# A change to a kernel

A Trainium2 kernel in Tile. Each change is traced through the code before it is run; then its result is given, and at the end why.

## The inputs

From the reference program:

~~~python
D_MODEL = 1024
BATCH = 1
SEQ = 512
DEPTH = 2
GRID_W = 64
CTX_LEN = 256
BRANCH = 256
MIX_WIDTH = 4 * BRANCH
CONV_K = 3
ATT_HEADS = 4
ATT_KV_HEADS = 2
HEAD_DIM = 64
ROPE_THETA = 10000.0
Q_BLOCK = 128
HG_HEADS = 4
HG_DK = BRANCH // HG_HEADS
HG_DV = BRANCH // HG_HEADS
HG_CHUNK = 64
FN_GROUPS = 4
FN_DIM = BRANCH // FN_GROUPS
EPS = 1e-6
IN_SPLITS = (256, 256, 256, 256,
             256, 128, 128, 256,
             256, 256, 256, 256, 256,
             256, 256)
IN_COLS = 3584
DEPTH_2 = 1
MEM_LEN = 256
ATTN_HEADS = 8
ATTN_KV_HEADS = 2
ATTN_HEAD_DIM = 64
ATTN_GROUP = ATTN_HEADS // ATTN_KV_HEADS
WINDOW = 128
ATTN_BLOCK = 128
DN_HEADS = 4
DN_HEAD_K = 128
DN_HEAD_V = 128
DN_CONV = 5
DN_CHUNK = 64
N_DIRS = 2
CROSS_HEADS = 4
CROSS_HEAD_DIM = D_MODEL // CROSS_HEADS
D_FF = -(-8 * D_MODEL // (3 * 256)) * 256
ATTN_WIDTH = ATTN_HEADS * ATTN_HEAD_DIM
DN_WIDTH = DN_HEADS * DN_HEAD_V
MIX_WIDTH_2 = ATTN_WIDTH + DN_WIDTH
_drawn_inputs = setup_inputs
def setup_inputs(seed=0):
    out = dict(first_inputs(seed))
    for name, value in second_inputs(seed + 1).items():
        if name != "x":
            out[name + "_2"] = value
    return out
def setup_inputs(seed=0):
    import zlib
    import numpy as np
    out = dict(_drawn_inputs(seed))
    spreads = {}
    factors = {'ctx': 6.41,
     'q_norm_g': 8.0,
     'k_norm_g': 8.0,
     'hgrn_lb': 4.22,
     'hgrn_norm_g': 2.711,
     'g_dn_out_2': 4.08,
     'attn_sink_2': 41.129,
     'g_mix_post_2': 3.407,
     'g_cross_pre_2': 4.478,
     'g_mem_2': 2.889,
     'g_cross_post_2': 12.92,
     'g_ffn_pre_2': 10.842,
     'g_ffn_post_2': 22.671}
    for name, (base, spread) in spreads.items():
        noise = np.random.default_rng([zlib.crc32(name.encode()), seed]).standard_normal(out[name].shape)
        drawn = base * np.exp(spread * noise) if base else spread * noise
        out[name] = __import__('jax').numpy.asarray(drawn.astype(out[name].dtype))
    for name, factor in factors.items():
        out[name] = (out[name] * factor).astype(out[name].dtype)
    return out
~~~

## The kernel

This version passes the check below. Parts that the changes do not touch are left out, as marked.

~~~python
from contextlib import ExitStack
from itertools import chain
import numpy as np
import concourse.bass as bass
import concourse.tile as tile
from concourse import mybir
F32 = mybir.dt.float32
F32R = mybir.dt.float32r
BF16 = mybir.dt.bfloat16
I32 = mybir.dt.int32
AF = mybir.ActivationFunctionType
ALU = mybir.AluOpType
AX = mybir.AxisListType
PSUM = bass.MemoryType.PSUM
DRAM = bass.MemoryType.DRAM
D = 1024
S = 512
CTX = 256
T = S + CTX
# ... lines 20 to 57 left out
        same = (s // (2 * h)) == (u // (2 * h))
        mk[lv, 0] = same & (s % (2 * h) < h) & (u % (2 * h) >= h)
        mk[lv, 1] = same & (s % (2 * h) >= h) & (u % (2 * h) < h)
    same = (s // 8) == (u // 8)
# ... lines 62 to 101 left out
    def tile(self, shape, dt, tag, **kw):
        return self.places[tag].pop(0)()
class K:
    order = ((0, 1), (2, 3))
    korder = (4, 5, 6, 7, 0, 1, 2, 3)
    def __init__(self, tc, I, out, dbg=None):
        self.tc, self.nc, self.I, self.out = tc, tc.nc, I, out
        self.dbg = dbg or (lambda name, ap: None)
        self.pool_lo = False
    def build(self):
        tc = self.tc
        with ExitStack() as es:
            self.cst = es.enter_context(tc.tile_pool(name="cst", bufs=1))
            self.wp = es.enter_context(tc.tile_pool(name="wp", bufs=2))
# ... lines 116 to 120 left out
            self.ps = es.enter_context(tc.tile_pool(name="ps", bufs=2, space=PSUM, reuse_waits="tile"))
            self.part1()
            with tc.tile_pool(name="ps2", bufs=2, space=PSUM, reuse_waits="tile") as self.ps_s:
                self.part2()
    def psum(self, tag, shape, name=None):
        w = int(np.prod(shape[1:]))
        full, bufs = (1024, self.scbufs) if tag == "sc" else (512, 2)
        t = (self.ps if tag in ("mm", "tr") else self.ps_s).tile([128, full], F32, tag=tag, name=name or tag, bufs=bufs)
        v = t[: shape[0], :w]
        if len(shape) == 3:
            v = v.rearrange("p (a b) -> p a b", b=shape[2])
        elif len(shape) == 4:
            v = v.rearrange("p (a b c) -> p a b c", b=shape[2], c=shape[3])
        elif len(shape) == 5:
            v = v.rearrange("p (a b c d) -> p a b c d", b=shape[2], c=shape[3], d=shape[4])
        return v
    def mm3(self, out, ah, al, bh, bl, start, stop):
        mm = self.nc.tensor.matmul
        mm(out, ah, bh, start=start, stop=False)
        mm(out, ah, bl, start=False, stop=False)
        mm(out, al, bh, start=False, stop=stop)
    def split(self, src, hi, lo, eng=None):
        self.nc.scalar.activation(hi, src, AF.Copy)
        (eng or self.nc.vector).tensor_tensor(lo, src, hi.bitcast(F32), ALU.subtract)
    def load_early(self):
        nc, cst, I = self.nc, self.cst, self.I
        early = cst.tile([128, 256], F32, name="early")
        nc.scalar.dma_start(early, I["p_early"])
        self.ident, rows = early[:, :128], early[:, 128:]
        self.mhalf = cst.tile([128, 32], F32, name="mhalf")
        nc.vector.memset(self.mhalf, -0.5)
        cps = self.psum("sm", [128, 128])
# ... lines 153 to 177 left out
    def load_late(self, tp):
        nc, cst, I = self.nc, self.cst, self.I
# ... lines 180 to 185 left out
        cps = self.psum("sm", [128, 128])
# ... lines 187 to 201 left out
    def wraw(self, srcs, kk, cols):
        t = self.wp.tile([128, kk, cols], F32, tag="raw", name="raw", bufs=2)
        for c0, ap in srcs:
            n = int(np.prod(ap.shape[1:]))
            dst = t[:, :, c0:c0 + n]
            if len(ap.shape) == 3:
                for b in range(ap.shape[1]):
                    w = ap.shape[2]
                    self.nc.sync.dma_start(
                        dst[:, :, b * w:(b + 1) * w], ap[:, b, :].rearrange("(k p) c -> p k c", p=128)
                    )
            else:
                self.nc.sync.dma_start(dst, ap.rearrange("(k p) c -> p k c", p=128))
        return t
    def wsplit(self, raw_view):
        shp = list(raw_view.shape)
        cols = int(np.prod(shp[2:]))
        per = 512 // cols if 512 % cols == 0 else 2
        out = []
        for k0 in range(0, shp[1], per):
            n = min(per, shp[1] - k0)
            src = raw_view[:, k0:k0 + n]
            hi, lo = (self.wp.tile([128, 512], F32R, tag=t, name=t, bufs=2 * self.wbufs)[:, :n * cols] for t in ("wh", "wl"))
            f = lambda t: t.rearrange("p (k c) -> p k c", k=n)
            if len(shp) == 4:
                v = lambda t: t.rearrange("p (k a b) -> p k a b", k=n, a=shp[2])
            else:
                v = f
            self.split(src, v(hi), v(lo), self.nc.gpsimd if self.pool_lo else None)
            out += [(f(hi)[:, k], f(lo)[:, k]) for k in range(n)]
        return out
# ... lines 233 to 240 left out
        tr = self.psum("tr", [128, 4, 128])
# ... lines 242 to 253 left out
    def mod_first(self, mp, side):
# ... lines 255 to 258 left out
        def load(k):
            raw = mp.tile([128, 2048], F32, tag="mraw", name="mraw", bufs=5)
# ... lines 261 to 263 left out
        for k in range(8):
            raw = raws[k]
# ... lines 266 to 280 left out
        for _ in side:
# ... lines 282 to 284 left out
    def mod_rest(self):
        nc, w = self.nc, self.I["w_mod"]
        self.gd_ = [self.dr.tile([2, 1024], F32, tag=f"gate{l}", name=f"gate{l}") for l in range(2)]
        def gates(l):
            acc = self.mp.tile([128, 512], F32, tag="macc", name="macc", bufs=2)
            self.mod_rows(acc, l, 2048, 2)
            for k2 in range(4):
                raw = self.wp.tile([128, 2, 1024], F32, tag="raw", name="raw", bufs=2)
# ... lines 293 to 309 left out
        for k in range(8):
            raw = self.wp.tile([128, 2048], F32, tag="raw", name="raw", bufs=2)
# ... lines 312 to 347 left out
                t = pool.tile([128, w], F32, tag="xt", name="xt", bufs=3)
# ... lines 349 to 358 left out
    def lat_gemm(self, us, tags):
        ps = [self.psum(t, [128, 512], "gl") for t in tags]
# ... lines 361 to 376 left out
    def unit_cp(self, srcs, perm=False):
        raw = self.wraw(srcs, 8, 256)
        if not perm:
            return [self.wsplit(raw[:, :, 128 * j:128 * j + 128]) for j in range(2)]
        rv = raw.rearrange("p k (h g d) -> p k g h d", h=2, g=2)
        return [self.wsplit(rv[:, :, g]) for g in range(2)]
# ... lines 383 to 386 left out
    def part1(self):
        tc, nc, I = self.tc, self.nc, self.I
        with ExitStack() as es:
            self.mp = es.enter_context(tc.tile_pool(name="mp", bufs=1))
# ... lines 391 to 402 left out
    def start(self, sp):
        nc, I = self.nc, self.I
        A, B = self.mod_first(sp, self.start_ctx(sp))
        self.xh, self.xl = self.xt_tiles(True)
        sl = slice(S, T)
        for k in range(8):
            t = self.xc[:, k]
            nc.vector.tensor_scalar(t, t, A[:, 1, k:k + 1], B[:, 1, k:k + 1], ALU.mult, ALU.add)
            self.split(t, self.xh[k][:, sl], self.xl[k][:, sl], nc.gpsimd if k % 3 == 1 else None)
        for i0 in (0, 2):
            xs = [self.rowscale(self.xrows[i], sp) for i in (i0, i0 + 1)]
            self.to_xT(xs, (i0, i0 + 1), self.xh, self.xl, A[:, 0], B[:, 0], sp)
    def start_ctx(self, sp):
        nc, I = self.nc, self.I
        self.xc = sp.tile([128, 8, CTX], F32, tag="xc", name="xc", bufs=1)
        xs = []
        for i in range(2):
            h = sp.tile([128, 1024], F32, tag="h", name="h", bufs=6)
            nc.sync.dma_start(h, I["ctx"][0, 128 * i:128 * i + 128, :])
            xs.append(h)
        yield
        for h in xs:
            self.rowscale(h, sp)
        for k in range(8):
            tr = self.psum(("mm", "tr")[k % 2], [128, 256])
            for i in range(2):
                nc.tensor.transpose(tr[:, 128 * i:128 * i + 128], xs[i][:, 128 * k:128 * k + 128], self.ident)
# ... lines 430 to 433 left out
            yield
    def layer(self, l):
        tc, nc, I = self.tc, self.nc, self.I
# ... lines 437 to 442 left out
        n = T if need else S
        with tc.tile_pool(name="yh", bufs=1, reuse_waits="tile") as self.yhp:
            with self.psum_pool(2), tc.tile_pool(name="at", bufs=2, reuse_waits="tile") as ap:
                self.attention(l, w_in, need, ap)
                early = [self.split_y(self.yhp, k, n) for k in self.korder[:3]]
                if l:
                    self.mkp = ap
                    for _ in range(4):
                        next(self.mem)
            with self.psum_pool(), tc.tile_pool(name="ow", bufs=2, reuse_waits="tile") as op:
                self.out_proj(l, need, early, op)
    def split_z(self, z, pr):
        zh, zl = zip(*z)
# ... lines 456 to 462 stand in the diff
        lo = self.mp.tile([128, T], F32R, tag="y", name="yl", bufs=9)
        self.split(self.y[k][:, :n], h, lo[:, :n], self.nc.gpsimd if k % 3 == 2 else None)
        return h, lo
    def gemm_rows(self, ps, yh, yl, wu, i, h, start, stop):
        sl = slice(128 * i, 128 * i + 128)
        for k in range(4):
            self.mm3(ps, yh[4 * h + k][:, sl], yl[4 * h + k][:, sl], *wu[k], start and k == 0, stop and k == 3)
    def out_raw(self, l, c, h):
        nc = self.nc
        w = self.I["w_out"][l][:, 512 * c:512 * c + 512]
        raw = self.wp.tile([128, 4, 512], F32, tag="raw", name="raw", bufs=2)
        if h:
            nc.sync.dma_start(raw[:, 0:2], w[0:256].rearrange("(k p) c -> p k c", p=128))
            for v in range(2):
                nc.sync.dma_start(raw[64 * v:64 * v + 64, 2:4], w[256 + 128 * v:384 + 128 * v].rearrange("(g d) c -> d g c", d=64))
        else:
            nc.sync.dma_start(raw, w[512:1024].rearrange("(k p) c -> p k c", p=128))
        return raw
    def out_proj(self, l, need, early, op):
        nc, I = self.nc, self.I
        gd = self.gd_[l]
        ys = early + [self.split_y(op, k, T if need else S) for k in self.korder[len(early):]]
        yh, yl = zip(*ys)
        gt = []
        for s in range(2 if need else 1):
            g = op.tile([128, 1024], F32, tag="gt", name="gt")
            nc.sync.dma_start(g, gd[s:s + 1, :].to_broadcast([128, 1024]))
            gt.append(g)
        if l:
            fg = op.tile([128, 1024], F32, tag="gt", name="fg")
            nc.sync.dma_start(fg, I["final_g"][None, :].to_broadcast([128, 1024]))
        xh, xl = self.xt_tiles(need)
        units = iter([(c, hf) for _ in range(2) for c in range(2) for hf in range(2)])
        split = lambda: self.wsplit(self.out_raw(l, *u)) if (u := next(units, None)) else None
        w = split()
        for grp in (((4, 5), (0, 1)), ((2, 3),)) if need else (((0, 1),), ((2, 3),)):
            hs, ss = {}, {}
            order = [i for pr in grp for i in pr]
            for i in order:
                h = op.tile([128, 1024], F32, tag="hn", name="hn", bufs=4)
                if l:
                    src = self.hd[0][128 * i:128 * i + 128, :]
                else:
                    src = I["ctx"][0, 128 * (i - 4):128 * (i - 4) + 128, :] if i >= 4 else I["x"][0, 128 * i:128 * i + 128, :]
                nc.sync.dma_start(h, src)
                hs[i] = h
                ss[i] = op.tile([128, 8], F32, tag="ss", name="ss", bufs=6)
            for c in range(2):
                cs = slice(512 * c, 512 * c + 512)
                tags = [("mm", "sm")[n // 2 ^ c] for n in range(4)]
                ps = {i: self.psum(t, [128, 512], "wo") for i, t in zip(order, tags)}
                for hf in range(2):
                    for i in order:
                        self.gemm_rows(ps[i], yh, yl, w, i, hf, hf == 0, hf == 1)
                    w = split()
                for i in order:
                    t = op.tile([128, 512], F32, tag="t", name="t", bufs=3)
                    nc.vector.tensor_tensor(t, ps[i], gt[1 if i >= 4 else 0][:, cs], ALU.mult)
# ... lines 521 to 548 left out
        self.xh, self.xl = xh, xl
    def memkv(self, mk):
        nc, I = self.nc, self.I
# ... lines 552 to 579 left out
        for c in range(4):
            raw = self.wraw([(0, w[:, 1024 + 256 * c:1280 + 256 * c])], 8, 256)
            u = self.wsplit(raw)
            for i in range(2):
                p = self.psum("mm", [128, 256])
                for k in range(8):
                    sl = slice(128 * i, 128 * i + 128)
# ... lines 587 to 591 left out
    def tp_panel(self, src):
        raw = self.wraw([(0, src)], 8, 256)
        w = self.wsplit(raw)
        for i in range(6):
            ps = self.psum("mm", [128, 256], "tp")
            sl = slice(128 * i, 128 * i + 128)
# ... lines 598 to 602 left out
    def hgrn(self, l, w_in, need, hp):
# ... lines 604 to 611 left out
        qs = [None, None]
# ... lines 613 to 662 left out
    def hgrn_pair(self, l, j, kk, lf, q, ivt, need, nt, hp):
# ... lines 664 to 675 left out
        for d in range(2):
            St = hp.tile([128, 64, 24], F32, tag="S", name="S")
# ... lines 678 to 681 left out
            for (c0, n) in ((512, 256), (0, 512)):
                out = need or c0 == 0
                sl = slice(c0, c0 + n)
# ... lines 685 to 805 left out
        on = big[:, :768].rearrange("p (i h v) -> p i h v", i=6, h=2)
# ... lines 807 to 824 left out
    def gate(self, tiles, w, need, perm=False):
# ... lines 826 to 830 left out
    def attention(self, l, w_in, need, ap):
# ... lines 832 to 835 left out
        for i, ps in self.tp_panel(w_in[:, 1280:1536]):
# ... lines 837 to 850 left out
        for g in range(2):
            q2.append(ap.tile([128, T], F32, tag="aq2", name="aq2"))
# ... lines 853 to 855 left out
            if g == 0:
                kT = ap.tile([128, T], F32, tag="P", name="kT", bufs=2)
# ... lines 858 to 878 left out
        kh, qs = [], {}
# ... lines 880 to 887 left out
                t = ap.tile([128, 128 * nq], F32R, tag="qs", name="qs", bufs=4)
# ... lines 889 to 897 left out
        for i in ((4, 5) if need else ()) + (0, 1, 2, 3):
            k0, nk = (0, 6) if i < 4 else (4, 2)
            for g in range(2):
                PTs = []
                for h in range(2):
                    hs = slice(64 * h, 64 * h + 64)
# ... lines 904 to 915 left out
                    P = ap.tile([128, T], F32, tag="P", name="P", bufs=2)
# ... lines 917 to 938 left out
        for _ in other:
            pass
    def fourier_tabs(self, need, ap):
        nc, I = self.nc, self.I
# ... lines 943 to 952 left out
    def fourier(self, l, w_in, need, tabs, ap):
        nc, I = self.nc, self.I
# ... lines 955 to 961 left out
        for j in range(2):
            for (c0, n) in self.segs(need):
# ... lines 964 to 974 left out
                ab = ap.tile([128, 2, 256], F32, tag="fab", name="fab", bufs=1)
# ... lines 976 to 982 left out
                ps = []
# ... lines 984 to 1028 left out
    def part2(self):
        tc, nc, I = self.tc, self.nc, self.I
        with tc.tile_pool(name="mk", bufs=1, reuse_waits="tile") as mk:
# ... lines 1032 to 1035 left out
        with tc.tile_pool(name="yq", bufs=1, reuse_waits="tile") as self.ypool:
            self.order = ((1, 2), (0, 3))
            self.mix(self.ypool)
        with tc.tile_pool(name="co", bufs=8, reuse_waits="tile") as co:
            yh = [co.tile([128, S], F32R, tag="oh", name="oh") for _ in range(8)]
            yl = [co.tile([128, S], F32R, tag="ol", name="ol") for _ in range(8)]
            with tc.tile_pool(name="ca", bufs=2, reuse_waits="tile") as cp:
# ... lines 1043 to 1045 left out
            with tc.tile_pool(name="o3", bufs=2, reuse_waits="tile") as op:
                raw = lambda c, h: self.wraw([(0, w[512 * h:512 * h + 512, 512 * c:512 * c + 512])], 4, 512)
# ... lines 1048 to 1057 left out
    def mix_raw(self, c, h):
        nc = self.nc
        w = self.I["w_out_2"][0][:, 512 * c:512 * c + 512]
        raw = self.wp.tile([128, 4, 512], F32, tag="raw", name="raw", bufs=2)
        if h:
            nc.sync.dma_start(raw, w[512:1024].rearrange("(k p) c -> p k c", p=128))
        else:
            for v in range(2):
                nc.sync.dma_start(raw[64 * v:64 * v + 64], w[256 * v:256 * v + 256].rearrange("(g d) c -> d g c", d=64))
        return raw
    def pair_gemm(self, ys, rawf, halves, alone=False):
        units = iter([(c, hf) for _ in self.order for c in range(2) for hf in halves])
        split = lambda: self.wsplit(rawf(*u)) if (u := next(units, None)) else None
        u = split()
        for n, pr in enumerate(self.order):
            for c in range(2):
                ps = {i: self.psum(("mm", "s")[c], [128, 512], "rg") for i in pr}
                for hf in halves:
                    for j, i in enumerate(pr):
                        self.gemm_rows(ps[i], *ys[n], u, j if alone else i, hf, hf == halves[0], hf == halves[1])
                    u = split()
                yield ps
    def rows_gemm(self, prods, gain, xi, xo, gpre, op):
        nc = self.nc
        g = op.tile([128, 1024], F32, tag="pg", name="pg", bufs=1)
        nc.sync.dma_start(g, gain.to_broadcast([128, 1024]))
        self.xh, self.xl = self.xt_tiles()
        gp = ROWS[gpre]
        for pr in self.order:
# ... lines 1087 to 1093 left out
            for c in range(2):
                ps = next(prods)
                cs = slice(512 * c, 512 * c + 512)
                for i in pr:
                    junk = op.tile([128, 512], F32, tag="junk", name="junk", bufs=2)
                    nc.scalar.activation(junk, ps[i], AF.Square, accum_out=st[i][:, c:c + 1])
                    nc.vector.tensor_tensor(rows[i][:, cs], ps[i], g[:, cs], ALU.mult)
            for i in pr:
                self.post(rows[i], xin[i], st[i], xo, i)
            self.to_xT([xin[i] for i in pr], pr, self.xh, self.xl, self.col[:, gp:gp + 8], None, op)
# ... lines 1104 to 1110 left out
        self.rpow(st[:, 7:8], st[:, 6:7], 1.0 / D, EPS, 1)
        nc.vector.tensor_scalar(x, r, st[:, 7:8], None, ALU.mult)
    def cp512(self, w):
        p = self.psum("mm", [128, 512])
        for k in range(8):
            self.mm3(p, *w[k], self.xh[k], self.xl[k], k == 0, k == 7)
        return p
# ... lines 1118 to 1128 stand in the diff
        self.next_unit = next_unit
# ... lines 1130 to 1192 stand in the diff
    def mix_out(self, wa, dp):
        z = dp.tile([128, 8, 2, 256], F32R, tag="LT", name="z", bufs=1)
        ys = [self.split_z([(z[:, k, 0], z[:, k, 1]) for k in range(8)], self.order[0])]
        prods = self.pair_gemm(ys, self.mix_raw, (1, 0), True)
        first = [next(prods) for _ in range(2)]
        z = [dp.tile([128, 2, 256], F32R, tag=f"cp{g}{h}", name="z") for g in range(2) for h in range(4)]
        ys.append(self.split_z([(t[:, 0], t[:, 1]) for t in z], self.order[1]))
# ... lines 1200 to 1202 left out
            def f():
                if tag not in parts:
                    parts[tag] = dp.tile([128, n, 1024], F32, tag=tag, name="ro", bufs=1)
                return parts[tag][:, j]
            return f
        op = Slots(pg=[new(wa, "rp2", 1024)], junk=[lambda: dp.tile([128, 512], F32, tag="acc", name="junk", bufs=2)] * 8,
                   rows=[new(dp, "M64", 1024), new(dp, "M6", 1024), part("LT", 0, 4), part("LT", 1, 4)],
# ... lines 1210 to 1215 stand in the diff
                p = self.psum("mm", [128, 512])
                for k in range(8):
# ... lines 1218 to 1228 stand in the diff
        pi_ = dp.tile([128, S, 2], I32, tag="LT", name="pos", bufs=1)
        p32 = I["positions_2"].bitcast(I32)
        nc.scalar.dma_start(pi_.rearrange("p s t -> p (s t)"), p32.to_broadcast([128, 2 * S]))
        a = wa.tile([128, S], F32, tag="rt", name="ra", bufs=2)
        n = wa.tile([128, S], F32, tag="rt", name="rn", bufs=2)
        nc.vector.tensor_copy(a, pi_[:, :, 0])
        nc.vector.tensor_scalar(a, a, self.invf[:, 0:1], None, ALU.mult)
        magic = 12582912.0
        nc.vector.tensor_scalar(n, a, float(np.float32(0.5 / np.pi)), magic, ALU.mult, ALU.add)
        nc.vector.tensor_scalar(n, n, -magic, None, ALU.add)
        rest = 2 * np.pi
        for _ in range(4):
            e = np.floor(np.log2(rest)) - 7
            cc = float(np.floor(rest / 2.0 ** e) * 2.0 ** e)
            rest -= cc
            nc.vector.scalar_tensor_tensor(a, n, -cc, a, ALU.mult, ALU.add)
        lim = 3.1415925
        nc.vector.tensor_scalar(a, a, lim, -lim, ALU.min, ALU.max)
        nc.scalar.activation(self.rp2[:, 1], a, AF.Sin, scale=self.invf[:, 1:2])
        nc.vector.tensor_scalar(n, a, -1.0, None, ALU.mult)
        nc.vector.tensor_tensor(a, a, n, ALU.max)
        nc.vector.tensor_scalar(a, a, -1.0, float(np.float32(np.pi / 2)), ALU.mult, ALU.add)
        nc.scalar.activation(self.rp2[:, 0], a, AF.Sin)
    def rotate(self, x, wa):
        nc = self.nc
        t = wa.tile([128, S], F32, tag="rt", name="rt", bufs=2)
        for a in range(4):
            b = a ^ 1
            nc.scalar.dma_start(t[32 * a:32 * a + 32], x[32 * b:32 * b + 32])
        nc.vector.tensor_tensor(t, t, self.rp2[:, 1], ALU.mult)
        nc.vector.tensor_tensor(x, x, self.rp2[:, 0], ALU.mult)
        nc.vector.tensor_tensor(x, x, t, ALU.add)
    def window_split(self, aq, ak):
        nc = self.nc
        half = [slice(0, 64), slice(64, 128)]
        kx = [self.xp.tile([128, S], F32R, tag="xl", name="kx") for _ in range(3)]
        qx = {}
        for n in range(2):
            a, b = half[n], half[1 - n]
            nc.scalar.activation(kx[n][a], ak[a], AF.Copy)
            nc.vector.tensor_copy(kx[n][b], kx[n][a].bitcast(F32))
            nc.vector.tensor_tensor(kx[2][a], ak[a], kx[n][a].bitcast(F32), ALU.subtract)
        for g in range(4):
            for n in range(2):
                a, b = half[n], half[1 - n]
                qx[g, n] = t = self.xp.tile([128, S], F32R, tag="xh", name="qx")
                nc.scalar.activation(t[a], aq[g][a], AF.Copy)
                nc.vector.tensor_tensor(t[b], aq[g][a], t[a].bitcast(F32), ALU.subtract)
        return qx, kx
    def window(self, qx, kx, V, wa):
        nc = self.nc
        nsk = wa.tile([128, 8], F32, tag="nsk", name="nsk", bufs=1)
        nc.vector.tensor_scalar(nsk, self.bc[:, 16:24], -1.0, None, ALU.mult)
        for i in (1, 2, 0, 3):
            b0, b1 = max(0, i - 1), min(3, i + 1)
            nk = b1 - b0 + 1
            for g in range(4):
                PTs = []
                for n in range(2):
                    hs = slice(64 * n, 64 * n + 64)
                    hd = 4 * n + g
                    s_ = self.psum("s", [128, 128 * nk])
                    masks = [(0, 0)] * (b0 < i) + [(nk - 1, 1)] * (b1 > i)
                    qi = qx[g, n][:, 128 * i:128 * i + 128]
                    ks = slice(128 * b0, 128 * b0 + 128 * nk)
                    nc.tensor.matmul(s_, qi, kx[n][:, ks], start=True, stop=False)
                    nc.tensor.matmul(s_, qi[hs], kx[2][hs, ks], start=False, stop=not masks)
                    for mi, (kb, m) in enumerate(masks):
                        nc.tensor.matmul(s_[:, 128 * kb:128 * kb + 128], self.identb, self.wmask[:, m],
                                         start=False, stop=mi == len(masks) - 1)
                    st = wa.tile([128, 8], F32, tag="st", name="st", bufs=8)
                    nc.vector.tensor_reduce(st[:, 0:1], s_, AX.X, ALU.max)
                    nc.vector.tensor_scalar(st[:, 1:2], st[:, 0:1], -0.125, nsk[:, hd:hd + 1], ALU.mult, ALU.min)
                    P = wa.tile([128, 512], F32, tag="aq", name="P", bufs=4)[:, :128 * nk]
                    nc.scalar.activation(P, s_, AF.Exp, scale=0.125, bias=st[:, 1:2], accum_out=st[:, 2:3])
                    nc.scalar.activation(st[:, 3:4], self.bc[:, 16 + hd:17 + hd], AF.Exp, bias=st[:, 1:2])
                    nc.vector.tensor_tensor(st[:, 4:5], st[:, 2:3], st[:, 3:4], ALU.add)
                    nc.vector.reciprocal(st[:, 5:6], st[:, 4:5])
                    nc.vector.tensor_scalar(P, P, st[:, 5:6], None, ALU.mult)
                    tr = self.psum("tr", [128, 128 * nk])
                    for ii in range(nk):
                        nc.tensor.transpose(tr[:, 128 * ii:128 * ii + 128], P[:, 128 * ii:128 * ii + 128], self.ident)
                    PT = wa.tile([128, 384], F32, tag="PT", name="PT", bufs=4)[:, :128 * nk]
                    nc.scalar.activation(PT, tr, AF.Copy)
                    PTs.append(PT)
                o = self.psum("tr", [128, 128])
                for n in range(2):
                    hs = slice(64 * n, 64 * n + 64)
                    for kb in range(nk):
                        nc.tensor.matmul(o[hs], V[:, b0 + kb, hs], PTs[n][:, 128 * kb:128 * kb + 128],
                                         start=(kb == 0), stop=(kb == nk - 1))
                nc.scalar.activation(self.y[g][:, 128 * i:128 * i + 128], o, AF.Copy)
                yield
    def dn_gates(self, ab, dp):
        nc = self.nc
        f = lambda nm: dp.tile([128, 32], F32, tag=nm, name=nm)
        v3 = lambda t: t.rearrange("p (e i) -> p e i", i=4)
        x, e, t, r, g = f("dx"), f("de_"), f("dt"), f("drr"), f("dg")
        self.beta, self.gc, self.E = f("beta"), f("gc"), f("E")
        nc.scalar.activation(self.beta, ab[:, 8:16].rearrange("p e i -> p (e i)"), AF.Sigmoid)
        nc.vector.tensor_tensor(v3(x), ab[:, 0:8], self.bc[:, 8:16, None].to_broadcast([128, 8, 4]), ALU.add)
        nc.vector.tensor_scalar(t, x, -1.0, None, ALU.mult)
        nc.vector.tensor_tensor(t, x, t, ALU.min)
        nc.scalar.activation(e, t, AF.Exp)
        nc.vector.tensor_scalar(t, e, 2.0, None, ALU.add)
        nc.vector.reciprocal(t, t)
        nc.vector.tensor_tensor(e, e, t, ALU.mult)
        nc.vector.tensor_tensor(t, e, e, ALU.mult)
        nc.vector.tensor_scalar(r, t, 1.0 / 17, 1.0 / 15, ALU.mult, ALU.add)
        for k in (13, 11, 9, 7, 5, 3, 1):
            nc.vector.tensor_tensor(r, r, t, ALU.mult)
            nc.vector.tensor_scalar(r, r, 1.0 / k, None, ALU.add)
        nc.vector.tensor_tensor(r, r, e, ALU.mult)
        nc.vector.tensor_scalar(x, x, 0.0, None, ALU.max)
        nc.vector.scalar_tensor_tensor(x, r, 2.0, x, ALU.mult, ALU.add)
        al = dp.tile([128, 8], F32, tag="al", name="al")
        nc.scalar.activation(al, self.bc[:, 0:8], AF.Exp)
        nc.vector.scalar_tensor_tensor(v3(g), v3(x), -1.0, al[:, :, None].to_broadcast([128, 8, 4]), ALU.mult, ALU.mult)
        cs = self.psum("sm", [128, 2, 16])
        for d in range(2):
            nc.tensor.matmul(cs[:, d], self.tri[:, d], g[:, 16 * d:16 * d + 16], start=True, stop=True)
        nc.vector.tensor_copy(self.gc, cs.rearrange("p d e -> p (d e)"))
        nc.scalar.activation(self.E, self.gc, AF.Exp)
        tr = self.psum("sm", [32, 128])
        nc.tensor.transpose(tr, self.gc, self.ident)
        gr = dp.tile([32, 128], F32, tag="gr", name="gr")
        nc.vector.tensor_copy(gr, tr)
# ... lines 1356 to 1372 stand in the diff
                    pad = dp.tile([128, 516], F32, tag="pad", name="pad", bufs=2)
                    nc.gpsimd.memset(pad[:, 0:2], 0.0)
                    nc.gpsimd.memset(pad[:, 514:516], 0.0)
                    ps = self.cp512(u)
                    if hh:
                        self.next_unit()
                    nc.scalar.activation(pad[:, 2:514], ps, AF.Copy)
                    acc = dp.tile([128, S], F32, tag="acc", name="acc", bufs=2)
                    for t in (2, 0, 1, 3, 4):
                        cw = self.col2[:, 12 * t + a:12 * t + a + 1]
                        if t == 2:
                            nc.scalar.activation(acc, ps, AF.Copy, scale=cw)
                        else:
                            nc.vector.scalar_tensor_tensor(acc, pad[:, t:t + 512], cw, acc, ALU.mult, ALU.add)
                    if grp == 2:
                        x = acc
                    else:
                        x = dp.tile([128, S], F32, tag=f"cp{grp}{h}", name="cp")
                    nc.scalar.activation(x, acc, AF.Silu)
                    if grp:
# ... lines 1393 to 1413 stand in the diff
                    else:
                        sq = dp.tile([128, S], F32, tag="acc", name="sq", bufs=2)
                        nc.scalar.activation(sq, x, AF.Square)
                        sp = self.psum("sm", [128, 4])
                        for i in range(4):
                            nc.tensor.matmul(sp[:, i:i + 1], sq[:, 128 * i:128 * i + 128], self.tri[:, 0, 127:128],
# ... lines 1420 to 1429 stand in the diff
        r0 = 16 * d + 4 * h
        for j, t in enumerate(gb):
            nc.sync.dma_start(t, self.gd[r0 + 2 * j:r0 + 2 * j + 2, :].rearrange("i t -> (i t)")[None, :].to_broadcast([128, 256]))
        return gb
    def decay(self, h, d, gb):
        nc = self.nc
        out = [gb[i // 2][:, 128 * (i % 2):128 * (i % 2) + 128] for i in range(4)]
        r0 = 16 * d + 4 * h
        last = 127 if d == 0 else 0
        for j, t in enumerate(gb):
            nc.vector.tensor_copy(self.glb[:, r0 + 2 * j:r0 + 2 * j + 2], t[:, last::128])
# ... lines 1441 to 1444 left out
    def dn_lower(self, k, Ds, dp):
        nc = self.nc
        ud = self.dr.tile([32, 4096], F32, tag="ud", name="ud")
        nd = self.dr.tile([32, 4096], F32, tag="nd", name="nd")
        rows = lambda t: t.rearrange("e (p t) -> p e t", t=32)
        blocks = lambda t: t.rearrange("e (a c) -> (e a) c", a=4)
        Lc = dp.tile([128, 2, 4, 4, 32], F32, tag="M64", name="Lc")
# ... lines 1452 to 1457 stand in the diff
                sl = slice(128 * i, 128 * i + 128)
                nc.tensor.matmul(G[:, i], k[h][:, sl], k[h][:, sl], start=True, stop=True)
            for d in range(2):
                self.decay(h, d, Ds[h, d])
                for i in range(4):
                    nc.vector.scalar_tensor_tensor(LT[:, d, i], G[:, i], self.bs[:, d, 4 * h + i:4 * h + i + 1], Ds[h, d][i // 2][:, 128 * (i % 2):128 * (i % 2) + 128],
                                                   ALU.mult, ALU.mult)
            l1 = l1s[:, h]
            for a in range(4):
                qs = slice(32 * a, 32 * a + 32)
                nc.scalar.activation(Lc[qs, 0, h], LT[qs, 0, :, qs], AF.Copy, scale=-1.0)
                nc.scalar.activation(l1[qs].rearrange("p (i t) -> p i t", i=4), LT[qs, 1, :, qs], AF.Copy, scale=-1.0)
            nc.vector.transpose(Lc[:, 1, h].rearrange("p i t -> p (i t)"), l1)
        nc.sync.dma_start(rows(ud), Lc.rearrange("p d h i t -> p (d h i) t"))
        U = dp.tile([128, 1056], F32, tag="M64", name="U")
        nc.sync.dma_start(U[:, :1024], blocks(ud))
        nc.vector.memset(U[:, 0:1024:33], 1.0)
        V = U.rearrange("p (b r) -> p b r", r=528)[:, :, :512].rearrange("p b (s t) -> p b s t", t=32)
        for i in range(1, 16):
            tmp = dp.tile([128, 512], F32, tag="X2", name="tmp")[:, :2 * i * i].rearrange("p (b j k) -> p b j k", b=2, j=i)
            nc.vector.tensor_tensor(tmp, V[:, :, 0:i, 0:i], V[:, :, 0:i, i:i + 1].rearrange("p b k o -> p b o k")
                                    .to_broadcast([128, 2, i, i]), ALU.mult)
            nc.vector.tensor_reduce(V[:, :, 0:i, i:i + 1].rearrange("p b j o -> p b (j o)"), tmp, AX.X, ALU.add)
        W = U[:, :1024].rearrange("p (s t) -> p s t", t=32)
        X = dp.tile([128, 16, 16], F32, tag="gb", name="X")
        for j in range(0, 16, 2):
            tmp = dp.tile([128, 512], F32, tag="X2", name="tmp")[:, :32 * (16 - j)].rearrange("p (s t k) -> p s t k", s=2, t=16)
            nc.vector.tensor_tensor(tmp, W[:, j:j + 2, j:16][:, :, None, :].to_broadcast([128, 2, 16, 16 - j]),
                                    W[:, j:16, 16:32].rearrange("p k t -> p t k")[:, None].to_broadcast([128, 2, 16, 16 - j]), ALU.mult)
            nc.vector.tensor_reduce(X[:, j:j + 2], tmp, AX.X, ALU.add)
        for j in range(0, 16, 2):
            tmp = dp.tile([128, 512], F32, tag="X2", name="tmp")[:, :32 * (j + 2)].rearrange("p (s t k) -> p s t k", s=16, t=2)
            nc.vector.tensor_tensor(tmp, X[:, :, :j + 2][:, :, None, :].to_broadcast([128, 16, 2, j + 2]),
                                    W[:, 16:18 + j, 16 + j:18 + j].rearrange("p k t -> p t k")[:, None].to_broadcast([128, 16, 2, j + 2]), ALU.mult)
            nc.vector.tensor_reduce(W[:, :16, 16 + j:18 + j], tmp, AX.X, ALU.add)
        nc.sync.dma_start(blocks(nd), U[:, :1024])
        C = dp.tile([128, 2, 16, 32], F32, tag="M64", name="C")
        nc.sync.dma_start(C.rearrange("p d u t -> p (d u) t"), rows(nd))
        return LTa, C
    def dn_qk(self, q, k, AT):
        nc = self.nc
        for h in range(4):
            QK = self.psum("sm", [128, 4, 128])
            for i in range(4):
                sl = slice(128 * i, 128 * i + 128)
                nc.tensor.matmul(QK[:, i], k[h][:, sl], q[h][:, sl], start=True, stop=True)
            for d in range(2):
                for j, t in enumerate(AT[h, d]):
                    nc.vector.tensor_tensor(t, t, QK[:, 2 * j:2 * j + 2].rearrange("p i t -> p (i t)"), ALU.mult)
            yield
    def dn_solve(self, q, k, kT, vT, MTa, AT, dp):
        nc = self.nc
        MT = {(d, h): MTa[:, d, 4 * h:4 * h + 4] for d in range(2) for h in range(4)}
        glb = self.glb
        gl = dp.tile([128, 32], F32, tag="gl", name="gl")
        nc.scalar.activation(gl, glb, AF.Exp)
# ... lines 1514 to 1516 left out
        bs = self.bs.rearrange("p d e -> p (d e)")
        nE = dp.tile([128, 32], F32, tag="nE", name="nE")
        nc.vector.tensor_scalar(nE, self.E, -1.0, None, ALU.mult)
        o = dp.tile([128, 2, S], F32, tag="M6", name="o")
        o = [o[:, 0], o[:, 1], dp.tile([128, S], F32, tag="X2", name="o2"), self.ypool.tile([128, S], F32, tag="y", name="o3", bufs=9)]
        o = [t.rearrange("p (h v) -> p h v", h=4) for t in o]
        Sd = dp.tile([128, 2, 4, 128], F32, tag="M64", name="S")
# ... lines 1524 to 1539 left out
                    rt = dp.tile([128, 4, 128], F32, tag="pad", name="r0", bufs=2)
# ... lines 1541 to 1607 left out
        tr = self.psum("sm", [128, 4, 128])
# ... lines 1609 to 1613 left out
    def dn_inverse(self, LT, C, dp):
# ... lines 1615 to 1617 left out
        mm = nc.tensor.matmul
        M0 = dp.tile([128, S], F32, tag="pad", name="M0", bufs=2).rearrange("p (u t) -> p u t", t=32)
# ... lines 1620 to 1622 left out
        M64 = dp.tile([128, 16, 64], F32, tag="M6", name="M6")
# ... lines 1624 to 1634 left out
        X = dp.tile([128, 512], F32, tag="X2", name="X").rearrange("p (u t) -> p u t", t=32)
# ... lines 1636 to 1650 left out
        X2 = dp.tile([128, 16, 64], F32, tag="M64", name="X2")
# ... lines 1652 to 1667 left out
    def cross(self, cp, yh, yl):
        nc, I = self.nc, self.I
# ... lines 1670 to 1681 left out
        for h in range(4):
            PT = cp.tile([128, 2, 512], F32, tag="PT", name="PT", bufs=2)
            for i in range(4):
# ... lines 1685 to 1690 left out
                P = cp.tile([128, 256], F32, tag="P", name="P", bufs=3)
# ... lines 1692 to 1703 left out
    def ffn(self):
        tc, nc, I = self.tc, self.nc, self.I
# ... lines 1706 to 1708 left out
        with tc.tile_pool(name="fa", bufs=1, reuse_waits="tile") as fa:
            ah = [fa.tile([128, S], F32R, tag=f"ah{j}", name="ah") for j in range(nf)]
            al = [fa.tile([128, S], F32R, tag=f"al{j}", name="al") for j in range(nf)]
            with tc.tile_pool(name="ft", bufs=2, reuse_waits="tile") as ft:
# ... lines 1713 to 1720 left out
            with tc.tile_pool(name="fo", bufs=1, reuse_waits="tile") as fo:
# ... lines 1722 to 1728 left out
                for c in range(2):
                    cs = slice(512 * c, 512 * c + 512)
                    ps = [self.psum(("mm", "s", "tr", "sm")[2 * c + i // 2], [128, 512]) for i in range(4)]
                    for k0 in range(0, nf, 4):
                        kk = min(4, nf - k0)
                        raw = self.wraw([(0, wd[128 * k0:128 * (k0 + kk), cs])], kk, 512)
                        u = self.wsplit(raw)
                        for i in range(4):
                            sl = slice(128 * i, 128 * i + 128)
# ... lines 1738 to 1790 left out
~~~

## The check

Each version is built for the chip and then run in the instruction-level simulator with its race detector on. The run must end, and the outputs must be finite and agree with the reference within bounds. A version can fail by a data race, a semaphore race, a deadlock, NaN or inf, wrong values, a read of memory that it has not written, or a refusal by the build. The simulator fills memory that was never written with NaN and refuses most reads of bytes that still belong to an earlier tile. Tile gives a tile its slot at its first write; tiles of one tag take their slots in the order in which the code first writes them, while other ready work may be reordered; a deadlock over slots is found when the kernel is built.

## Change 1, to the kernel above

~~~diff
--- before.py
+++ after.py
@@ -456,7 +456,7 @@
         for k in (4, 5, 6, 7, 0, 1, 2, 3):
             src = pair(self.y[k], pr)
             v = (lambda t: t) if len(src.shape) == 2 else (lambda t: t.rearrange("p (a c) -> p a c", c=128))
-            self.split(src, v(zh[k]), v(zl[k]))
+            self.split(src, v(zh[k]), v(zl[k]), self.nc.gpsimd if k % 2 else None)
         return zh, zl
     def split_y(self, pool, k, n):
         h = pool.tile([128, n], F32R, tag="yh", name="yh", bufs=8 - 3 if pool is not self.yhp else 3)
@@ -1118,11 +1118,9 @@
     def mix(self, yp):
         tc, nc, I = self.tc, self.nc, self.I
         w = I["w_in_2"][0]
-        units = iter([lambda c=c: self.unit_cp([(0, w[:, c:c + 256])]) for c in range(1280, 2304, 256)]
-                     + [lambda c=c: self.unit_cp([(0, w[:, c:c + 256])]) for c in (768, 1024)]
-                     + [lambda: [self.wsplit(self.wraw([(0, w[:, 512:640])], 8, 128))]]
+        units = iter([lambda c=c: self.unit_cp([(0, w[:, c:c + 256])]) for c in (1280, 2304, 1536, 1792, 2048, 768, 1024)]
                      + [lambda c=c: self.unit_cp([(0, w[:, c:c + 128]), (128, w[:, c + 256:c + 384])], True) for c in (0, 128)]
-                     + [lambda c=c: self.unit_cp([(0, w[:, c:c + 256])]) for c in (2304, 2560)])
+                     + [lambda: self.unit_cp([(0, w[:, 2560:2816])])])
         self.ahead = []
         def next_unit():
             self.ahead.append(next(units, lambda: None)())
@@ -1130,63 +1128,78 @@
         self.y = [yp.tile([128, S], F32, tag="y", name="y", bufs=9) for k in range(8)]
         with tc.tile_pool(name="wa", bufs=2, reuse_waits="tile") as wa, \
                 tc.tile_pool(name="dn", bufs=1, reuse_waits="tile") as dp:
-            raw = self.wraw([(0, w[:, 640:768]), (128, w[:, 2816:2832])], 8, 144)
-            u = self.wsplit(raw)
-            V = wa.tile([128, 4, 128], F32, tag="V", name="V", bufs=1)
-            ab = dp.tile([128, 16, 4], F32, tag="ab", name="ab")
-            for i in range(4):
-                ps = self.psum("mm", [128, 144])
-                sl = slice(128 * i, 128 * i + 128)
+            next_unit()
+            Ds = {}
+            ak = wa.tile([128, S], F32, tag="ak", name="ak", bufs=1)
+            def panel():
+                raw = self.wraw([(0, w[:, 640:768]), (128, w[:, 2816:2832])], 8, 144), self.wraw([(0, w[:, 512:640])], 8, 128)
+                u = []
                 for k in range(8):
-                    self.mm3(ps, self.xh[k][:, sl], self.xl[k][:, sl], *u[k], k == 0, k == 7)
-                if i == 3:
-                    next_unit()
-                nc.scalar.activation(V[:, i, :], ps[:, 0:128], AF.Copy)
-                nc.vector.tensor_copy(ab[:, :, i], ps[:, 128:144])
-            self.dn_gates(ab, dp)
-            self.glb = dp.tile([128, 32], F32, tag="glb", name="glb")
-            Ds = {(h, d): self.decay_rows(h, d) for h in range(4) for d in range(2)}
-            self.rope2(wa, dp)
+                    t = dp.tile([128, 2, 272], F32R, tag=("M64", "M6", "cp00", "cp01", "cp02", "cp03", "cp12", "cp13")[k], name="u")
+                    self.split(raw[0][:, k], t[:, 0, 0:144], t[:, 1, 0:144])
+                    self.split(raw[1][:, k], t[:, 0, 144:], t[:, 1, 144:])
+                    u.append((t[:, 0], t[:, 1]))
+                akt = dp.tile([128, 4, 128], F32, tag="X2", name="akt")
+                self.V = V = wa.tile([128, 4, 128], F32, tag="V", name="V", bufs=1)
+                ab = dp.tile([128, 16, 4], F32, tag="ab", name="ab")
+                for i in range(4):
+                    ps = self.psum("mm", [128, 272])
+                    sl = slice(128 * i, 128 * i + 128)
+                    for k in range(8):
+                        self.mm3(ps, self.xh[k][:, sl], self.xl[k][:, sl], *u[k], k == 0, k == 7)
+                    nc.scalar.activation(V[:, i, :], ps[:, 0:128], AF.Copy)
+                    nc.vector.tensor_copy(ab[:, :, i], ps[:, 128:144])
+                    nc.scalar.activation(akt[:, i], ps[:, 144:], AF.Copy)
+                self.dn_gates(ab, dp)
+                self.glb = dp.tile([128, 32], F32, tag="glb", name="glb")
+                Ds.update({(h, d): self.decay_rows(h, d) for h in range(4) for d in range(2)})
+                self.rope2(wa, dp)
+                tr = self.psum("tr", [128, 512])
+                for i in range(4):
+                    nc.tensor.transpose(tr[:, 128 * i:128 * i + 128], akt[:, i], self.ident)
+                nc.scalar.activation(ak, tr, AF.Copy)
+                self.rotate(ak, wa)
             ss = dp.tile([128, 2, 16], F32, tag="ss", name="ss")
             self.pool_lo = True
-            k, kT = self.dn_proj(1, ss, dp)
+            gates = self.dn_out_gates()
+            k, kT = [], dp.tile([128, 4, 4, 128], F32, tag="tp1", name="tp")
+            for _ in self.dn_proj(1, k, kT, ss, dp):
+                if len(k) == 2:
+                    panel()
+                    for _ in range(4):
+                        next(gates)
             cv = self.dn_lower(k, Ds, dp)
-            _, vT = self.dn_proj(2, ss, dp)
-            dq, _ = self.dn_proj(0, ss, dp)
+            dq, vT = [], []
+            for _ in self.dn_proj(2, None, vT, ss, dp):
+                pass
+            for _ in self.dn_proj(0, dq, None, ss, dp):
+                pass
             side = self.dn_qk(dq, k, Ds)
-            u, = self.ahead.pop()
-            ak = wa.tile([128, S], F32, tag="ak", name="ak", bufs=1)
-            p = self.cp512(u)
-            next_unit()
-            nc.scalar.activation(ak, p, AF.Copy)
-            self.rotate(ak, wa)
-            next(side)
             aq = []
-            for g2 in range(2):
-                for u in self.ahead.pop():
-                    q = wa.tile([128, S], F32, tag="aq", name="aq", bufs=4)
-                    p = self.cp512(u)
-                    if len(aq) % 2:
-                        next_unit()
-                    nc.scalar.activation(q, p, AF.Copy)
-                    self.rotate(q, wa)
-                    aq.append(q)
-                    next(side, None)
-            gates = self.dn_out_gates()
-            for n, _ in zip((2, 2, 2, 2, 0, 0, 0, 0), self.dn_inverse(*cv, dp)):
+            qs = self.window_q(aq, wa)
+            for _ in range(3):
+                next(qs)
+                next(qs)
+                next(side, None)
+            for _ in side:
+                pass
+            for n, _ in zip((1,1,0,0,0,0,0,0), self.dn_inverse(*cv, dp)):
                 for _ in range(n):
+                    next(qs, None)
+            for _ in qs:
+                pass
+            self.pool_lo = False
+            solve = self.dn_solve(dq, k, kT, vT, cv[0], Ds, dp)
+            for _ in range(0):
+                next(solve)
+            win = iter(())
+            for n, _ in enumerate(solve):
+                for _ in range(2 if n in (0,1,) else 0):
                     next(gates, None)
-            solve = self.dn_solve(dq, k, kT, vT, cv[0], Ds, dp)
-            for _ in range(4):
-                next(gates, None)
-                next(solve)
-            for _ in gates:
-                pass
-            win = self.window(*self.window_split(aq, ak), V, wa)
-            for _ in range(0):
-                next(win)
-            for _ in solve:
-                next(win, None)
+                if n == 1:
+                    win = self.window(*self.window_split(aq, ak), self.V, wa)
+                for _ in range(1 if n < 12 else 1):
+                    next(win, None)
             for _ in win:
                 pass
             self.mix_out(wa, dp)
@@ -1210,6 +1223,21 @@
                    px=[part("tp1", 0, 2), part("tp1", 1, 2), part("LT", 2, 4), part("LT", 3, 4)],
                    pst=[lambda: dp.tile([128, 8], F32, tag="pst", name="pst", bufs=4)] * 4)
         self.rows_gemm(chain(first, prods), self.I["g_mix_post_2"], 0, 1, "g_cross_pre_2", op)
+    def window_q(self, aq, wa):
+        for g2 in range(2):
+            for n, u in enumerate(self.ahead.pop()):
+                q = wa.tile([128, S], F32, tag="aq", name="aq", bufs=4)
+                p = self.psum("mm", [128, 512])
+                for k in range(8):
+                    self.mm3(p, *u[k], self.xh[k], self.xl[k], k == 0, k == 7)
+                    if k == 3:
+                        yield
+                if n:
+                    self.next_unit()
+                self.nc.scalar.activation(q, p, AF.Copy)
+                self.rotate(q, wa)
+                aq.append(q)
+                yield
     def dn_out_gates(self):
         for h2 in range(2):
             for hh, u in enumerate(self.ahead.pop()):
@@ -1218,11 +1246,10 @@
                     self.mm3(p, *u[k], self.xh[k], self.xl[k], k == 0, k == 7)
                     if k % 4 == 4 - 1 and k < 7:
                         yield
-                if hh and not h2:
+                if hh:
                     self.next_unit()
                 self.nc.scalar.activation(self.y[4 + 2 * h2 + hh], p, AF.Silu)
                 yield
-        self.pool_lo = False
     def rope2(self, wa, dp):
         nc, I = self.nc, self.I
         self.rp2 = wa.tile([128, 2, S], F32, tag="rp2", name="rp2", bufs=1)
@@ -1356,17 +1383,16 @@
         self.gd = self.dr.tile([32, 128], F32, tag="gd", name="gd")
         nc.sync.dma_start(self.gd, gr)
         self.dbg("gc", self.gc)
-    def dn_proj(self, grp, ss, dp):
-        nc = self.nc
-        cps, tps = [], []
+    def dn_proj(self, grp, cps, tps, ss, dp):
+        nc = self.nc
         if grp == 1:
             self.ri = dp.tile([128, 16], F32, tag="ri", name="ri")
             self.bs = dp.tile([128, 2, 16], F32, tag="bs", name="bs")
-            xts = dp.tile([128, 4, 4, 128], F32, tag="tp1", name="tp")
+            self.e = dp.tile([128, 16], F32, tag="sse", name="sse")
             half = dp.tile([128, 4], F32, tag="half", name="half")
             nc.vector.memset(half, 0.5)
-        if True:
-            for h2 in range(2):
+        for h2 in range(2):
+            if True:
                 for hh, u in enumerate(self.ahead.pop()):
                     h = 2 * h2 + hh
                     a = 4 * grp + h
@@ -1393,21 +1419,18 @@
                         tr = self.psum("sm", [128, 4, 128])
                         for i in range(4):
                             nc.tensor.transpose(tr[:, i], x[:, 128 * i:128 * i + 128], self.ident)
-                        xt = xts[:, h] if grp == 1 else dp.tile([128, 4, 128], F32, tag=f"tp{grp}{h}", name="tp")
+                        xt = tps[:, h] if grp == 1 else dp.tile([128, 4, 128], F32, tag=f"tp{grp}{h}", name="tp")
                     if grp == 1:
                         nc.vector.tensor_copy(xt, tr)
                         sq = dp.tile([128, 4, 128], F32, tag="acc", name="sq", bufs=2)
                         nc.scalar.activation(sq, tr, AF.Square)
                         nc.vector.tensor_reduce(ss[:, 0, 4 * h:4 * h + 4], sq, AX.X, ALU.add)
                         cps.append(x)
-                        tps = xts
                         hs = slice(4 * h, 4 * h + 4)
-                        e = dp.tile([128, 4], F32, tag="sse", name="sse", bufs=2)
+                        e = self.e[:, hs]
                         nc.vector.tensor_scalar(e, ss[:, 0, hs], EPS, None, ALU.add)
                         nc.gpsimd.tensor_tensor(self.ri[:, hs], e, half, ALU.pow)
                         nc.vector.reciprocal(e, e)
-                        nc.vector.tensor_tensor(self.bs[:, :, hs], e[:, None].to_broadcast([128, 2, 4]),
-                                                self.beta.rearrange("p (d e) -> p d e", d=2)[:, :, hs], ALU.mult)
                     elif grp == 2:
                         nc.vector.tensor_tensor(xt, tr, self.ri[:, 4 * h:4 * h + 4, None].to_broadcast([128, 4, 128]), ALU.mult)
                         tps.append(xt)
@@ -1420,10 +1443,10 @@
                                              start=True, stop=True)
                         nc.vector.tensor_copy(ss[:, 1, 4 * h:4 * h + 4], sp)
                         cps.append(x)
+            yield
         if grp == 0:
             self.rq = dp.tile([128, 16], F32, tag="rq", name="rq")
             self.rpow(self.rq, ss[:, 1], 128.0, 128.0 * EPS, 16)
-        return cps, tps
     def decay_rows(self, h, d):
         nc = self.nc
         gb = [self.xp.tile([128, CTX], F32, tag=("ch", "cl")[d], name="gb") for _ in range(2)]
@@ -1452,6 +1475,9 @@
         l1s = dp.tile([128, 4, 128], F32, tag="M6", name="l1")
         LTa = dp.tile([128, 2, 16, 128], F32, tag="LT", name="LT", bufs=1)
         for h in range(4):
+            hs = slice(4 * h, 4 * h + 4)
+            nc.vector.tensor_tensor(self.bs[:, :, hs], self.e[:, None, hs].to_broadcast([128, 2, 4]),
+                                    self.beta.rearrange("p (d e) -> p d e", d=2)[:, :, hs], ALU.mult)
             LT = LTa[:, :, 4 * h:4 * h + 4]
             G = self.psum("s", [128, 4, 128])
             for i in range(4):
~~~

### Trace

1. The hunks in order.
   - `split_z`: the low part of odd `k` moves to `nc.gpsimd`.
   - `mix`, unit list: order is now 1280, 2304, 1536, 1792, 2048, 768, 1024, perm 0, perm 128, 2560. The 512:640 unit leaves the list.
   - `mix`, body: `panel()` does V, gates and `ak` in one 272-wide GEMM. Weights go into `dn` tags M64, M6, cp00 to cp03, cp12, cp13; `akt` takes X2. Gates, q projections and window move.
   - `window_q`: new generator over `mm` tiles, with a yield inside each GEMM.
   - `dn_out_gates`: `next_unit` runs for both `h2`; `pool_lo = False` goes.
   - `dn_proj`: becomes a generator, lists passed in; `self.e` is [128,16], tag `sse`.
   - `dn_lower`: `self.bs` is computed here per head.

2. `split_z`. The Pool instruction is `tensor_tensor(lo, src, hi.bitcast(F32), ALU.subtract)`. Does any operand lie in PSUM, which the Trainium skill's PSUM page forbids to GpSimd? `src` is `pair(self.y[k], pr)`, an SBUF tile, and `zh`, `zl` are views of `dp` tiles. It is legal.

3. Unit queue by hand. `self.ahead` is popped from the end, so more than one entry would be a hazard.
   - The opening `next_unit()` gives [1280].
   - `dn_proj(1)`, h2=0, pops 1280; at hh=1 it loads 2304. It yields with `len(k) == 2`.
   - `panel()` touches no unit. Four `next(gates)` follow: pop 2304, yield at k=3, yield after `y[4]`, yield at k=3, then load 1536 and yield after `y[5]`.
   - `dn_proj(1)`, h2=1, pops 1536 and loads 1792.
   - `dn_proj(2)` pops 1792 and 2048, loading 2048 and 768. `dn_proj(0)` pops 768 and 1024, loading 1024 and perm 0.
   - `window_q` pops perm 0 and perm 128, loading perm 128 and 2560.
   - `gates`, h2=1, pops 2560; its `next_unit` gets the default `lambda: None` and appends None.
   Each consumer receives its old columns, and the queue never holds more than one live unit. No printed line pops the final None.

4. Panel columns. `ps` is [128,272]: 0:128 from `w[:, 640:768]`, 128:144 from 2816:2832, 144:272 from 512:640. `V`, `ab` and `akt` read exactly those. 272 fp32 are 1088 bytes, inside a 2 KiB bank. `mm3` starts at k=0 and stops at k=7 over `u[k]`, whose two halves are written by two `split` calls over 0:144 and 144:272, so all 272 columns are defined. `akt[:, i]` is token by channel; the transpose into `tr[:, 128*i:...]` gives channel by token, the layout `cp512` gave. `rotate(ak, wa)` reads `self.rp2`, which `rope2` writes just before.

5. Do the panel's borrowed tags collide with live tiles? At the call, k heads 0 and 1 live in cp10 and cp11, which are not borrowed. cp12 and cp13 are first written by `dn_proj` at h=2 and 3, after the panel GEMMs. cp00 to cp03 belong to group 0, later. M64 and M6 are next `Lc` and `l1`, in `dn_lower`. X2 is next `tmp` there. LT holds `pos` in `rope2`, then `LTa`. Every later holder waits only on panel work, which does not need it. The order has no cycle.

6. Both `raw` tiles are live together with `bufs=2`. The second waits for unit 2304's raw tile to be split, and that split does not depend on the panel. The `wh`/`wl` tiles of 2304 wait only on earlier GEMMs. No deadlock follows.

7. Reads moved ahead of writes. `self.beta` is written by `dn_gates` inside the panel, after heads 0 and 1 are projected; the old `bs` lines in `dn_proj` would have read it too early. They now stand in `dn_lower`, at the top of each `h`, before `self.bs[:, d, 4 * h + i...]` is read. `self.e[:, hs]` gets the sum, is read by the Pool `pow`, then is inverted in place; each `hs` belongs to one head. `self.e[:, None, hs]` is [128,1,4], broadcast to [128,2,4]. `self.glb` and `Ds` are filled in the panel, before `dn_lower` calls `decay`. This closes.

8. Generators. `dn_proj` must be run past its last yield for `rpow` of `rq`; `for _ in self.dn_proj(0, dq, None, ss, dp): pass` exhausts it. With `tps` None in group 0, `tps[:, h]` is evaluated only for group 1, and group 2 appends only to `vT`. `panel` has a local loop variable `k`, which is separate from the outer list. Heads are appended in order 0 to 3.

9. `window_q` has 8 yields. Three rounds of two finish q0 to q2, with three heads of `dn_qk`; `for _ in side` runs the fourth. In the `dn_inverse` loop the first `next(qs)` opens q3's `mm` tile and leaves it half accumulated through one segment of `dn_inverse`. Could this starve the two `mm` slots? The body of `dn_inverse` is left out. Even if it uses `mm`, q3's remaining matmuls need only `xh`, `xl` and a loaded unit, and its evacuation needs the fourth `aq` slot, free since `P` comes later. No further `mm` tile of `window_q` follows q3. Its bank is its own, so no other group's `first_mm` clears its bits.

10. Gates against `dn_solve`. `y[6]` and `y[7]` used to be written before `dn_solve` began if `dn_inverse` yields four times or more; now they come at n=0 and n=1. Does `dn_solve` read them sooner? Lines 1541 to 1607 are left out. The printed parts show the `o` accumulators and, near the end, a `tr` transpose; no printed line reads `y[6]` before the second yield. At least four solve yields exist, since the old code called `next(solve)` four times without a default, so n=1 is reached and the window is built.

11. `window_split` at n=1 takes `xh` and `xl` slots. The last readers of `self.xh` in `mix` are the gate matmuls for 2560, emitted just before, when the fourth remaining yield is reached after the `y[7]` activation. `aq` and `ak` are complete by then; `self.V` was set in the panel. `P` on tag `aq` needs one of the four `aq` tiles released, and their last readers are in `window_split`. `for _ in win` drains the remainder, so `y[0..3]` are complete before `mix_out`.

12. The `y` tag: eight y tiles and `o3` make nine, against `bufs=9`. The changed order of first writes cannot make any of them wait for a slot.

13. `pool_lo` becomes False after `qs` is drained, so `mix_out` splits on the Vector engine as before. The next `mix_raw` weights are unaffected.

14. Space. The borrowed tiles are 2 × 272 × 4 = 2176 bytes, against 2048 for a `cp` tile. Six cp tags grow by 128 bytes each, 768 in all; `sse` grows by 32 before padding. M64 already holds 4224 bytes and M6 4096. The total cannot be formed from the printed lines, and growth is under 1 KiB.

15. Weighing. No fault follows from the printed lines. The riskiest new access is the read of `self.beta` for `bs`, closed by the move into `dn_lower` after `panel()`. Next are `y[6]`/`y[7]` against the unseen part of `dn_solve`, and the 0.8 KiB of extra `dn` space; neither is shown to fail. The forecast is that the version passes.

Verdict before the run: it passes the check (chance of passing: 84 in 100).

### Result

The version passed the check.

## Why change 1 passed

A near version deadlocked:

~~~text
DeadlockException: Deadlock detected!
Tile ro_13195 (needed by I-13196, InstDMACopy from kernel.py::1083) is waiting for a slot of tag 'rp2' of pool 'wa' (bufs=1); all of that tag's slots are held by rp2_10376.
Tile ro_13213 (needed by I-13214, InstDMACopy from kernel.py::1090) is waiting for a slot of tag 'tp1' of pool 'dn' (bufs=1); all of that tag's slots are held by tp_10012.
Tile u_10159 (needed by I-10160, InstActivation from kernel.py::143) is waiting for a slot of tag 'cp10' of pool 'dn' (bufs=1); all of that tag's slots are held by cp_10053.
[cut]
~~~

From that version to this one:

~~~diff
--- before.py
+++ after.py
@@ -1136,5 +1136,5 @@
                 u = []
                 for k in range(8):
-                    t = dp.tile([128, 2, 272], F32R, tag=f"cp{k // 4}{k % 4}", name="u")
+                    t = dp.tile([128, 2, 272], F32R, tag=("M64", "M6", "cp00", "cp01", "cp02", "cp03", "cp12", "cp13")[k], name="u")
                     self.split(raw[0][:, k], t[:, 0, 0:144], t[:, 1, 0:144])
                     self.split(raw[1][:, k], t[:, 0, 144:], t[:, 1, 144:])
~~~

The place where this could most easily have broken is the set of `dn` slots that `panel()` borrows for its eight weight tiles. `panel()` runs inside the loop over `dn_proj(1, ...)` when `len(k) == 2`, so heads 0 and 1 have already written `x` under `cp10` and `cp11`. `dn_lower` still needs both tiles after the panel, through `k[h][:, sl]`, and so does `dn_qk`.

The near version named its tiles `f"cp{k // 4}{k % 4}"`, that is cp00 to cp03 and cp10 to cp13. Its message shows the collision: `u_10159` waits for `cp10`, held by `cp_10053`. With one slot per tag, that slot is freed only after readers which come behind the panel. `dn_qk` reads `k[h]` together with the query heads, whose tiles under cp00 to cp03 come after the panel's tiles of those tags, and the panel's GEMMs free those only once every `u[k]` is written. The wait therefore closes on itself; the other two printed waits are likely downstream of it.

The passing line puts `"M64", "M6"` in the list and leaves out cp10 and cp11. M64 and M6 are next taken by `Lc` and `l1` in `dn_lower`, cp12 and cp13 by heads 2 and 3, cp00 to cp03 by group 0, all first written after the panel. The rule comes from the stated slot behaviour and the message: with one slot per tag, a tag's next tile waits until its holder's last access, read or write, is done.

On a chip. No chip run of this version is shown, and a pass in the simulator leaves that open.

The trace in hindsight. The forecast was right. Step 5 decided it: it names cp10 and cp11 as live and unborrowed and finds the later holder of each borrowed tag. The near version's deadlock is exactly the case that step excludes.

Two sentences of the trace are false as written, without effect on the verdict. Step 7 says that `self.glb` is filled in the panel: the panel only calls `dp.tile` for it, and `decay`, called from `dn_lower`, writes it. Step 13 says that `mix_out` splits on the Vector engine as before: that holds for its weights, but `split_z`, which `mix_out` calls, now sends the low part of odd `k` to `nc.gpsimd`. Recounted: 2 × 272 × 4 is 2176 bytes, 128 above a cp tile of 2048; six such tags add 768. The 272 fp32 columns of `ps` are 1088 bytes.

Steps 9, 10 and 14 rested on left-out lines of `dn_inverse` and `dn_solve` and on an unseen space total. The pass settles those doubts for this build: q3's half-open `mm` tile starved nothing, `y[6]` and `y[7]` came soon enough, and the space sufficed.

To carry over. When a block moved between two trips of a producer loop borrows single-slot tags, list the tiles already written under those tags and check whether any of their remaining readers waits, by data or by a slot, for that block to finish.
